# A change to a kernel

A Trainium2 kernel in Tile. Each change is traced through the code before it is run; then its result is given, and at the end why.

## The inputs

From the reference program:

~~~python
D_MODEL = 1024
BATCH = 1
SEQ = 256
DEPTH = 2
DN_HEADS = 8
DN_DK = 128
DN_DV = 128
DN_CHUNK = 64
CONV_WIDTH = 4
QK_DIM = DN_HEADS * DN_DK
V_DIM = DN_HEADS * DN_DV
N_QKV_DN = 2 * QK_DIM + V_DIM
MOBA_HEADS = 8
MOBA_HD = 64
MOBA_DIM = MOBA_HEADS * MOBA_HD
MOBA_BLOCK = 256
MOBA_TOPK = 3
MOBA_Q_CHUNK = 128
N_BUCKETS = 32
REL_MAX_DIST = 128
N_BRANCH = 2
N_IN = N_QKV_DN + V_DIM + 2 * DN_HEADS + 3 * MOBA_DIM + N_BRANCH * D_MODEL
D_FF = 2816
N_EXPERTS = 8
MOE_TOPK = 2
D_EXPERT = 3584
N_DENSE = (DEPTH + 1) // 2
N_MOE = DEPTH // 2
DEEPNORM_ALPHA = (2 * DEPTH) ** 0.25
DEEPNORM_BETA = (8 * DEPTH) ** -0.25
LN_EPS = 1e-5
RMS_EPS = 1e-6
F32 = jnp.float32
kernel_name = 'hybrid_deltanet_moba_moe_deepnorm'
_drawn_inputs = setup_inputs
def setup_inputs(seed: int = 0) -> dict:
    key = jax.random.key(seed)
    ks = jax.random.split(key, 24)
    def nrm(k, shape, scale):
        return jax.random.normal(k, shape, F32) * scale
    x = nrm(ks[0], (BATCH, SEQ, D_MODEL), 1.0)
    w_in = nrm(ks[1], (DEPTH, D_MODEL, N_IN), D_MODEL ** -0.5)
    conv_w = nrm(ks[2], (DEPTH, CONV_WIDTH, N_QKV_DN), CONV_WIDTH ** -0.5)
    a_log = jnp.log(jax.random.uniform(ks[3], (DEPTH, DN_HEADS), F32, 1.0, 16.0))
    dt = jnp.exp(jax.random.uniform(ks[4], (DEPTH, DN_HEADS), F32, math.log(1e-3), math.log(1e-1)))
    dt_bias = dt + jnp.log(-jnp.expm1(-dt))
    dn_norm_w = 1.0 + nrm(ks[5], (DEPTH, DN_DV), 0.02)
    w_up_a = nrm(ks[6], (DEPTH, V_DIM, D_MODEL), V_DIM ** -0.5)
    w_up_b = nrm(ks[7], (DEPTH, MOBA_DIM, D_MODEL), MOBA_DIM ** -0.5)
    w_o = nrm(ks[8], (DEPTH, D_MODEL, D_MODEL), DEEPNORM_BETA * D_MODEL ** -0.5)
    rel_bias = nrm(ks[9], (MOBA_HEADS, N_BUCKETS), 0.3)
    ln1_g = 1.0 + nrm(ks[10], (DEPTH, D_MODEL), 0.02)
    ln1_b = nrm(ks[11], (DEPTH, D_MODEL), 0.02)
    ln2_g = 1.0 + nrm(ks[12], (DEPTH, D_MODEL), 0.02)
    ln2_b = nrm(ks[13], (DEPTH, D_MODEL), 0.02)
    ffn_w_gate = nrm(ks[14], (N_DENSE, D_MODEL, D_FF), D_MODEL ** -0.5)
    ffn_w_up = nrm(ks[15], (N_DENSE, D_MODEL, D_FF), D_MODEL ** -0.5)
    ffn_w_down = nrm(ks[16], (N_DENSE, D_FF, D_MODEL), DEEPNORM_BETA * D_FF ** -0.5)
    router_w = nrm(ks[17], (N_MOE, D_MODEL, N_EXPERTS), D_MODEL ** -0.5)
    router_b = nrm(ks[18], (N_MOE, N_EXPERTS), 0.01)
    exp_w_gate = nrm(ks[19], (N_MOE, N_EXPERTS, D_MODEL, D_EXPERT), D_MODEL ** -0.5)
    exp_w_up = nrm(ks[20], (N_MOE, N_EXPERTS, D_MODEL, D_EXPERT), D_MODEL ** -0.5)
    exp_w_down = nrm(ks[21], (N_MOE, N_EXPERTS, D_EXPERT, D_MODEL), DEEPNORM_BETA * D_EXPERT ** -0.5)
    return {'x': x, 'w_in': w_in, 'conv_w': conv_w, 'a_log': a_log, 'dt_bias': dt_bias,
            'dn_norm_w': dn_norm_w, 'w_up_a': w_up_a, 'w_up_b': w_up_b, 'w_o': w_o,
            'rel_bias': rel_bias, 'ln1_g': ln1_g, 'ln1_b': ln1_b, 'ln2_g': ln2_g, 'ln2_b': ln2_b,
            'ffn_w_gate': ffn_w_gate, 'ffn_w_up': ffn_w_up, 'ffn_w_down': ffn_w_down,
            'router_w': router_w, 'router_b': router_b, 'exp_w_gate': exp_w_gate,
            'exp_w_up': exp_w_up, 'exp_w_down': exp_w_down}
def setup_inputs(seed=0):
    import zlib
    import numpy as np
    out = dict(_drawn_inputs(seed))
    spreads = {}
    factors = {'dn_norm_w': 5.379, 'rel_bias': 2.886, 'router_b': 4.089}
    for name, (base, spread) in spreads.items():
        noise = np.random.default_rng([zlib.crc32(name.encode()), seed]).standard_normal(out[name].shape)
        drawn = base * np.exp(spread * noise) if base else spread * noise
        out[name] = jnp.asarray(drawn.astype(out[name].dtype))
    for name, factor in factors.items():
        out[name] = (out[name] * factor).astype(out[name].dtype)
    return out
~~~

## The kernel

This version passes the check below. Parts that the changes do not touch are left out, as marked.

~~~python
import math
from collections import deque
from contextlib import ExitStack, nullcontext
import numpy as np
import concourse.bass as bass
import concourse.tile as tile
from concourse import mybir
from concourse._compat import with_exitstack
F32 = mybir.dt.float32
F32R = mybir.dt.float32r
I32 = mybir.dt.int32
AF = mybir.ActivationFunctionType
ALU = mybir.AluOpType
AX = mybir.AxisListType
PSUM = bass.MemoryType.PSUM
DRAM = bass.MemoryType.DRAM
D = 1024
S = 256
DEPTH = 2
H = 8
DFF = 2816
NE = 8
DE = 3584
NB = 32
ALPHA = (2 * DEPTH) ** 0.25
LN_EPS = 1e-5
RMS_EPS = 1e-6
NEG = -1e30
HB = 2048
TAIL = (2, 4, 4, 4, 4)
HEAVY, LIGHT = (0, 2, 4), 64
PLACES = (1, 4, 2, 5, 3, 6, 7, 8)
SCRATCH = 256
MIX_ORDER = "P0 B I0 b0 P1 I1 D0 P2 I2 D1 P3 I3 D2 q0 k0 D3 m0 b2 m1 q1 b1 k1 b3 m2 m3 v0 a0 a1 a2 a3 u0 v1 u1"
MIX_HB = 40
FFN_HB = 2 * (DFF // 256) + DFF // 256
EXP_HB = 2 * (DE // 256) + DE // 256
C_ID, C_TRI, C_IOTA, C_LT, C_SUF, C_MSK, C_L32, C_L64, C_FLIP = 0, 1, 2, 3, 4, 5, 6, 7, 8
NCONST, NKEEP = 9, 4
class Weights:
    def __init__(self, tc, pool, depth):
        self.tc, self.nc, self.pool, self.depth = tc, tc.nc, pool, depth
        self.after = deque()
        self.raw = lambda: pool.tile([128, HB], F32, name="wraw", bufs=2)
        self.rings, self.n = [self.raw], 0
        self.early, self.pieces = deque(), deque()
        self.tail = ()
        self.todo, self.ready = deque(), deque()
    def plan(self, aps):
        self.todo.extend(aps)
    def load(self, parts=1):
# ... lines 52 to 61 left out
        wh = self.pool.tile([128, HB], F32R, name="wh", bufs=3)
        wl = self.pool.tile([128, HB], F32R, name="wl", bufs=3)
        cols = [slice(i, i + step) for i in range(0, HB, step)]
# ... lines 65 to 67 left out
        cols = [slice(i, i + step) for i in range(0, HB, step)]
# ... lines 69 to 75 left out
    def fill(self):
        while self.todo and len(self.ready) < self.depth:
            self.load()
    def get(self, ahead=True):
        if not self.ready:
            self.fill()
        r = self.ready.popleft()
        if ahead:
            self.fill()
        return r
@with_exitstack
def trunk_kernel(ctx: ExitStack, tc: tile.TileContext, a, out, upto=None, dbg=None):
    nc = tc.nc
    pe, act, dve, gp = nc.tensor, nc.scalar, nc.vector, nc.gpsimd
    const = ctx.enter_context(tc.tile_pool(name="const", bufs=1))
    wpool = ctx.enter_context(tc.tile_pool(name="wpool", bufs=3))
    xpool = ctx.enter_context(tc.tile_pool(name="xpool", bufs=1))
    dram = ctx.enter_context(tc.tile_pool(name="dram", bufs=1, space=DRAM))
    W = Weights(tc, wpool, 2)
    psum = ctx.enter_context(tc.tile_pool(name="psum", bufs=1, space=PSUM))
    def bank(t="aux"):
        return psum.tile([128, 512], F32, name=t, tag=t, bufs=1 if t[:2] == "dl" else 2)
    def bank2(t):
        return bank(t).rearrange("p (g n) -> p g n", g=2)
# ... lines 100 to 105 left out
    xh = xpool.tile([128, 2, 8, 128], F32R, name="xh", tag="xh")
    X = {"l": xpool.tile([128, 2, 8, 128], F32R, name="xl", tag="xl")}
    xd = dram.tile([128, 2, D], F32, name="xd")
    act.preload_act_table_set("natural_log_exp_and_others")
    attn = ExitStack()
    mixc = attn.enter_context(tc.tile_pool(name="mixc", bufs=1))
    with tc.tile_pool(name="start", bufs=1) as st:
        xt = st.tile([128, 2, 8, 128], F32, name="xt")
        def x_in(c, k):
            nc.sync.dma_start(xt[:, c, k], a["xT"][:, c, k])
            act.activation(xh[:, c, k], xt[:, c, k], AF.Copy)
            dve.tensor_sub(X["l"][:, c, k], xt[:, c, k], xh[:, c, k])
# ... lines 118 to 124 left out
    def bcast(src, n):
        return bass.AP(tensor=src.tensor, offset=src.offset, ap=[[0, 128], [1, n]])
    cst = const.tile([128, NKEEP, 128], F32, name="cst")
    small = mixc.tile([128, 4, 8], F32, name="small")
    wab = mixc.tile([128, DEPTH, 8, 16], F32, name="wab")
    cst2 = mixc.tile([128, NCONST - NKEEP, 128], F32, name="cst2")
    cw = mixc.tile([128, DEPTH, 24, 4], F32, name="cw")
    dnw = mixc.tile([128, DEPTH], F32, name="dnw")
    id16 = mixc.tile([32, 256], F32, name="id16")
# ... lines 134 to 145 left out
    ident, tri = cst[:, C_ID], cst[:, C_TRI]
    suf_m, msk, l32, l64, flip = [cst2[:, i - NKEEP] for i in (C_SUF, C_MSK, C_L32, C_L64, C_FLIP)]
    ones = const.tile([128, 128], F32, name="ones")
    gp.memset(ones, 1.0)
    zero = const.tile([128, 8], F32R, name="zero")
    act.activation(zero, ones[:, 0:8], AF.Copy, scale=0.0)
    ones_r = mixc.tile([128, 128], F32R, name="ones_r")
    act.activation(ones_r, ones, AF.Copy)
    eps = const.tile([128, 4], F32, name="eps")
    for i, v in enumerate((RMS_EPS, 128.0 * RMS_EPS, LN_EPS, 1.0)):
        gp.memset(eps[:, i:i + 1], v)
    bb = attn.enter_context(tc.tile_pool(name="attn", bufs=1)).tile([128, H, S], F32, name="bb")
    def build_bias(wk, stage):
        oh = wk.tile([128, 384], F32, name="sc")
        nc.scalar.dma_start(oh[0:33, 0:383], a["onehot"])
        rb = wk.tile([33, H], F32, name="rb", bufs=1)
        gp.memset(rb, NEG)
        nc.scalar.dma_start(rb[0:NB, :], a["rbT"])
        pt = bank("mo")
        pe.matmul(pt[0:H, 0:383], rb, oh[0:33, 0:383], start=True, stop=True)
        tv = wk.tile([128, 384], F32, name="ptr")
        act.activation(tv[0:H, 0:383], pt[0:H, 0:383], AF.Copy)
        td = dram.tile([H, 383], F32, name="td")
# ... lines 169 to 175 left out
    def ln_exp_after(ins):
        with tc.issue_after(ins.ins):
            act.preload_act_table_set("natural_log_exp_and_others")
    def mm3(o, lh, ll, rh, rl, first, last):
        pe.matmul(o, lh, rh, start=first, stop=False)
        pe.matmul(o, lh, rl, start=False, stop=False)
        return pe.matmul(o, ll, rh, start=False, stop=last)
    def fm(wh, wl, nk, k0, nk_all, rh, rl, o, g, ncol, whole=True):
        vh = wh.rearrange("p (k n) -> p k n", n=ncol)
        vl = wl.rearrange("p (k n) -> p k n", n=ncol)
        s = slice(g * 128, (g + 1) * 128)
        for k in range(nk):
            mm3(o, vh[:, k, s], vl[:, k, s], rh(k0 + k), rl(k0 + k), whole and k0 + k == 0, whole and k0 + k == nk_all - 1)
    def tm(wh, wl, nk, k0, nk_all, lh, ll, o, n0, ncol, n):
        vh = wh.rearrange("p (k n) -> p k n", n=ncol)
        vl = wl.rearrange("p (k n) -> p k n", n=ncol)
        for k in range(nk):
            last = mm3(o, lh(k0 + k), ll(k0 + k), vh[:, k, n0:n0 + n], vl[:, k, n0:n0 + n],
                       k0 + k == 0, k0 + k == nk_all - 1)
        return last
    def layer_norm(*args, **kw):
        with tc.high_priority():
            return layer_norm_(*args, **kw)
    def layer_norm_(c, r, halves, g, b, wk, nx, pt_new=None, nat=None):
        last = []
        stt = wk.tile([128, 2, 6], F32, name="lnst", bufs=2)
# ... lines 202 to 204 left out
        mv = wk.tile([128, 2], F32, name="lnmv", bufs=2)
        dve.bn_aggr(mv, stt)
        rs = wk.tile([128, 2], F32, name="lnrs", bufs=2)
# ... lines 208 to 231 left out
    zLU = [dram.tile([8, 129, 128], F32, name=f"zLU{i}") for i in range(2)]
    dAT = [dram.tile([4, 129, 128], F32, name=f"dAT{i}") for i in range(2)]
    with tc.tile_pool(name="zero", bufs=1) as zp:
        zt = zp.tile([128, 8, 128], F32, name="zt")
# ... lines 236 to 239 left out
    def mix_layer(l, right):
        with ExitStack() as es:
            keep = es.enter_context(tc.tile_pool(name="keep", bufs=1))
            zs = [keep.tile([128, 2, S], F32, name=f"zs{p}") for p in range(4)]
            mq = [keep.tile([128, 2, S], F32, name=f"mq{p}") for p in range(2)]
            obT = [mq[p // 2][:, p % 2] for p in range(4)]
            sg = {n: keep.tile([128, 4, 2, S], F32, name=f"sg{n}") for n in "ab"}
            with ExitStack() as es1:
                wk = es1.enter_context(tc.tile_pool(name="wkA", bufs=2))
# ... lines 249 to 255 left out
            carry = right.enter_context(tc.tile_pool(name="carry", bufs=1, side="right"))
            es2 = ExitStack()
            wk = es2.enter_context(tc.tile_pool(name="wkB", bufs=2, side="right"))
# ... lines 259 to 261 left out
    def mix_a(l, wk, zs, mq, obT, sg):
        aux = bank
# ... lines 264 to 267 left out
        one = wk.tile([128, 5, 16], F32, name="scal", bufs=1)
        wabs = wk.tile([128, 8, 32], F32R, name="wabs", bufs=1)
        act.activation(wabs[:, :, 0:16], wab[:, l], AF.Copy)
        dve.tensor_sub(wabs[:, :, 16:32], wab[:, l], wabs[:, :, 0:16])
        vb = wk.tile([128, 2, 512], F32, name="vb", bufs=1)
# ... lines 273 to 279 left out
        pt = aux()
# ... lines 281 to 283 left out
        abt = wk.tile([128, 384], F32, name="sc")[0:32, 0:S]
# ... lines 285 to 291 left out
        na = wk.tile([128, 8], F32, name="na", bufs=1)
# ... lines 293 to 307 left out
        dc = wk.tile([128, 24], F32, name="dc", bufs=1)
# ... lines 309 to 311 left out
        def conv(kind, p, acc):
            wh, wl = W.get()
            cp = wk.tile([128, 2, 260], F32, name="cp")
# ... lines 315 to 325 left out
        def col_sums(o, sq):
            sp_ = wk.tile([128, 2, 2, S], F32R, name="sqs", bufs=2)
            act.activation(sp_[:, 0], sq, AF.Copy)
            dve.tensor_sub(sp_[:, 1], sq, sp_[:, 0])
            for i in range(2):
                pe.matmul(o, ones_r, sp_[:, i], start=i == 0, stop=i == 1)
        def project():
            wh, wl = W.get()
            pp = bank2("pm")
            for g2 in range(2):
                fm(wh, wl, 8, 0, 8, xkh, xkl, pp[:, g2], g2, 256)
            return pp
        def heads_pair(p):
            kq = wk.tile([128, 2, 2, S], F32, name="kqr", bufs=1)
            acc = wk.tile([128, 3, 2, S], F32, name="cacc", bufs=2)
# ... lines 341 to 345 left out
            for kind, kqi, sc, ep in ((0, 1, 128.0, 1), (1, 0, 1.0, 0)):
                sq = wk.tile([128, 2, S], F32, name="sq", bufs=2)
# ... lines 348 to 358 left out
            vn = wk.tile([128, 2, 2, 128], F32, name="vnat", bufs=2)
            act.activation(vn, pv, AF.Copy)
            vnat[p] = vn
            at0 = wk.tile([128, 2, 2, S], F32, name="at0", bufs=3)
            at1 = wk.tile([128, 2, 2, 128], F32, name="at1", bufs=3)
            AT0[p], AT1[p] = at0, at1
            for g2 in range(2):
# ... lines 366 to 370 left out
                e = wk.tile([128, 3, 128], F32, name="em")
# ... lines 372 to 390 left out
        def blocks_ap(t, m0):
            src = t[:, :, :]
            return bass.AP(tensor=src.tensor, offset=src.offset + m0 * 129 * 128,
                           ap=[[16 * 129, 32], [128, 16], [1, 16]])
        def base_inverse(p):
            ab_ = wk.tile([32, 16, 16], F32, name="bA", bufs=1)
            nc.scalar.dma_start(ab_, blocks_ap(dAT[p % 2], 0))
            lu = wk.tile([32, 2, 16, 16], F32, name="bLU", bufs=1)
            lb = lu[:, 0]
            tb = wk.tile([32, 15, 16], F32, name="bT", bufs=1)
# ... lines 401 to 410 left out
            t_ = wk.tile([128, 2, 4, 128], F32, name=f"LU{p % 2}", bufs=1)
            nc.scalar.dma_start(t_.rearrange("p l m n -> p (l m) n"), zLU[p % 2][:, 0:128].rearrange("m p n -> p m n"))
            LU[p] = t_
        def delta_pair(p):
# ... lines 415 to 418 left out
            ymt = lambda: wk.tile([128, 4, 128], F32, name=f"ym{q}", bufs=1)
# ... lines 420 to 444 left out
            w01 = wk.tile([128, 2, 2, 128], F32, name=f"w01{q}", bufs=1)
            r1 = wk.tile([128, 2, 128], F32, name=f"r1{q}", bufs=1)
# ... lines 447 to 469 left out
            dve.tensor_mul(zs[p], zs[p], sq)
        def gates(n, *ii):
            for i in ii:
                act.activation(sg[n][:, i], project(), AF.Copy)
        qk = {}
        def moba_qk(which, i):
            pp = project()
            t_ = mq[i] if which == "q" else wk.tile([128, 2, S], F32, name="mbk")
            act.activation(t_, pp, AF.Copy, scale=0.125 if which == "q" else 1.0)
            qk[which, i] = t_
        def moba_group(gi):
            qT, kT = qk["q", gi // 2][:, gi % 2], qk["k", gi // 2][:, gi % 2]
            po = aux("mo")
            for hf in range(2):
# ... lines 484 to 488 left out
                s = wk.tile([128, 384], F32, name="sc")
                dve.tensor_add(s[:, 0:256], pscore[:, 0:256], bb[:, h])
                dve.tensor_add(s[:, 256:384], pscore[:, 256:384], bb[:, h, 128:256])
                st = wk.tile([128, 3, 2], F32, name="sst")
# ... lines 493 to 503 left out
                pt = wk.tile([128, 384], F32, name="ptr")
# ... lines 505 to 510 left out
        def up_a_first(n):
            if n == 0:
                for p in range(2):
                    oa.append(split_oa(wk.tile([128, 2, 2 * S], F32R, name="oas", tag="cacc", bufs=2), zs[p]))
            for _ in range(2):
                o = bank("aux" if n else "pm")
                add_zero(o, True)
                ua.append(o.rearrange("p (g n) -> p g n", g=2))
            up_a(ua, oa, n, 0)
        def up_b(n):
            sgb = sg["b"]
            if n == 0:
                ln_exp_after(act.activation(sgb, sgb, AF.Sigmoid))
                obh = wk.tile([128, 4, S], F32R, name="obh", tag="kqr", bufs=1)
                for p in range(4):
                    if p % 2 == 0:
                        obl = wk.tile([128, 2, S], F32R, name="obl", tag="cp", bufs=2)
# ... lines 528 to 548 left out
    def mix_up(l, wk, zs, sg, ua):
        sga, sgb = sg["a"], sg["b"]
        ln_exp_after(act.activation(sga, sga, AF.Sigmoid))
        oa23 = xpool.tile([128, 2, 2, 2 * S], F32R, name="oa23", tag="xl")
        oa = [split_oa(oa23[:, p - 2], zs[p]) for p in (2, 3)]
        mx = [[wk.tile([128, 2, S], F32R, name=f"mx{i}{j}", bufs=1) for j in "hl"] for i in range(4)]
# ... lines 555 to 566 left out
        return mx
    def split_oa(t_, src):
        src = src.rearrange("p h n -> p (h n)")
        act.activation(t_[:, 0], src, AF.Copy)
        dve.tensor_sub(t_[:, 1], src, t_[:, 0])
        return t_
    def add_zero(o, first):
        pe.matmul(o, zero[:, 0:1].to_broadcast([128, 128]), zero[:, 0:1].to_broadcast([128, 512]),
                  start=first, stop=not first)
    def up_a(ua, oa, n, half):
        wh, wl = W.get()
        for g in range(4):
            fm(wh, wl, 4, 4 * half, 8, lambda k: oa[k % 4 // 2][:, 0, k % 2 * S:(k % 2 + 1) * S],
               lambda k: oa[k % 4 // 2][:, 1, k % 2 * S:(k % 2 + 1) * S], ua[2 * n + g // 2][:, g % 2], g, 512, False)
    def mix_out(l, wk, mx, right):
        if l % 2 == 0:
            X["l"] = xpool.tile([128, 2, 8, 128], F32R, name="xl", tag="xl")
        gb = wk.tile([128, 2, D], F32, name="lngb", bufs=1)
        nc.scalar.dma_start(gb[:, 0], bcast(a["ln1_g"][l], D))
        nc.scalar.dma_start(gb[:, 1], bcast(a["ln1_b"][l], D))
        x = wk.tile([128, 2, D], F32, name="xin", bufs=1)
        nc.scalar.dma_start(x, a["x"] if l == 0 else xd)
        po = [[bank(), bank(f"dl{c}")] for c in range(2)]
        def wo(w, c, n, kh):
            cs = slice(c * 128, (c + 1) * 128)
            return tm(*w, 4, kh * 4, 8, lambda k: mx[k // 2][0][:, k % 2, cs], lambda k: mx[k // 2][1][:, k % 2, cs],
                      po[c][n], 0, 512, 512)
        for kh in range(2):
            w = W.get()
            wo(w, 0, 0, kh)
            wo(w, 1, 0, kh)
        W.pieces.extend([4, 4])
        w0, w1 = W.get(), W.get(False)
        nat, res = None, None
        if l % 2 == 0:
            res = right.tile([128, 2, D], F32, name="res")
        else:
            nat = [right.tile([128, 2, D], F32R, name=f"nat{i}") for i in range(2)]
            nat.append(xpool.tile([128, 2, 8, 128], F32, name="xt32", tag="xh"))
        for c in range(2):
# ... lines 607 to 609 left out
            r = wk.tile([128, D], F32, name="lnr", bufs=2)
            def halves(hf, c=c, r=r):
                dve.scalar_tensor_tensor(r[:, hf * 512:(hf + 1) * 512], x[:, c, hf * 512:(hf + 1) * 512], ALPHA,
                                         po[c][hf], op0=ALU.mult, op1=ALU.add)
            nx = res[:, c] if l % 2 == 0 else x[:, c]
            last = layer_norm(c, r, halves, gb[:, 0], gb[:, 1], wk, nx, lambda: bank("mo"), nat)
            if nat is None:
                W.after.append(last)
                if c == 0:
                    W.fill()
        if nat is not None:
            W.after.extend((last, list(last)))
        if dbg:
            dbg(f"x{l}", res if l % 2 == 0 else x)
        return res if l % 2 == 0 else nat
    def dense(l, x):
        with ExitStack() as es:
            wk = es.enter_context(tc.tile_pool(name="wkF", bufs=2))
            gb = wk.tile([128, 2, D], F32, name="lngb2", bufs=1)
            nc.scalar.dma_start(gb[:, 0], bcast(a["ln2_g"][l], D))
            nc.scalar.dma_start(gb[:, 1], bcast(a["ln2_b"][l], D))
            nb, xl = DFF // 256, X["l"]
            hh = [wk.tile([128, 2, S], F32R, name=f"hh{i}", bufs=1) for i in range(nb)]
            hl = [wk.tile([128, 2, S], F32R, name=f"hl{i}", bufs=1) for i in range(nb)]
            wait = []
            for i in range(nb):
                w = [W.get(), W.get()]
                for c in range(2):
                    cs = slice(c * 128, (c + 1) * 128)
                    pg = bank(("pm", "pm", "aux")[(2 * i + c) % 3])
                    for hb in range(2):
                        tm(*w[hb], 4, hb * 4, 8, lambda k: xh[:, c, k], lambda k: xl[:, c, k], pg, 0, 512, 512)
                    if wait:
                        ffn_act(*wait.pop())
                    wait.append((wk, pg, hh[i][:, :, cs], hl[i][:, :, cs], "mo"))
            last = ffn_act(*wait.pop())
            ln_exp_after(last[0])
            po = [[bank(), bank(f"dl{c}")] for c in range(2)]
            def down(w, i, c):
                cs = slice(c * 128, (c + 1) * 128)
                for n in range(2):
                    tm(*w, 2, 2 * i, 2 * nb, lambda k: hh[k // 2][:, k % 2, cs], lambda k: hl[k // 2][:, k % 2, cs],
                       po[c][n], n * 512, 1024, 512)
            nt = 3
            for i in range(nb - nt):
                w = W.get()
                for c in range(2):
                    down(w, i, c)
            tail = [W.get() for _ in range(nt - 2)]
            W.pieces.extend([4, 4])
            tail += [W.get(), W.get(False)]
            for c in range(2):
                for i in range(nt):
                    down(tail[i], nb - nt + i, c)
                r = wk.tile([128, D], F32, name="lnr", bufs=2)
                def halves(hf, c=c, r=r):
                    dve.scalar_tensor_tensor(r[:, hf * 512:(hf + 1) * 512], x[:, c, hf * 512:(hf + 1) * 512],
                                             ALPHA, po[c][hf], op0=ALU.mult, op1=ALU.add)
                last = layer_norm(c, r, halves, gb[:, 0], gb[:, 1], wk, x[:, c], lambda: bank("mo"))
                W.after.append(last)
                if c == 0:
                    W.fill()
# ... lines 672 to 674 left out
    def ffn_act(wk, pg, dh, dl, t_):
        sg = wk.tile([128, 256], F32, name="sg", bufs=2)
        silu = act.activation(sg, pg[:, 0:256], AF.Silu)
        mul = dve.tensor_mul(sg, sg, pg[:, 256:512])
        pt = bank(t_).rearrange("p (g n) -> p g n", g=4)
        for j in range(2):
            pe.transpose(pt[:, j], sg[:, j * 128:(j + 1) * 128], ident)
        act.activation(dh, pt[:, 0:2], AF.Copy)
        dve.tensor_sub(dl, pt[:, 0:2], dh)
        return silu, mul
    def moe(l, nat):
        with ExitStack() as es:
            wk = es.enter_context(tc.tile_pool(name="wkE", bufs=1))
            more = [wk.tile([128, HB], F32, name="wraw2", bufs=6) for _ in range(6)]
            raw_at = lambda p, t, n=1: p.tile([128, HB], F32, name=t + "r", tag=t, bufs=n)
            W.early.append(raw_at(xpool, "xl"))
            W.early.extend(raw_at(wk, "hb", 4) for i in range(4))
            W.early.extend(more)
            flag = wk.tile([128, 1], I32, name="flag")
            spg = wk.tile([128, 8, 8], F32, name="spg")
            srt = wk.tile([128, 8, 8], F32, name="srt")
            idx = wk.tile([128, 8], I32, name="idx")
            raw2 = lambda: wk.tile([128, HB], F32, name="wraw2", bufs=6)
            router(l, nat[2], wk, spg, srt, idx, flag)
            _, order = nc.values_load_multi_w_load_instructions(
                idx[0:1, 1:8], engines=[mybir.EngineType.SP], min_val=1, max_val=NE - 1)
            def sources(first):
                for e in range(NE):
                    for i in range(EXP_HB):
                        if e == 0 and i >= first:
                            yield a["w_exp"][0, i]
                        elif e:
                            yield a["w_exp"][bass.ds(order[e - 1], 1), i].rearrange("o p n -> (o p) n")
            W.plan(sources(EXP_HB))
            nath, natl = nat[:2]
            wy = es.enter_context(tc.tile_pool(name="wkY", bufs=1))
            y = wy.tile([128, 2, D], F32, name="y")
            W.early.append(y.rearrange("p c n -> p (c n)"))
            def run(base, W, tag):
                with ExitStack() as e1:
                    w1 = e1.enter_context(tc.tile_pool(name="wkX" + tag, bufs=1))
# ... lines 716 to 718 left out
                    ys = experts(l, base, w1, nath, natl, spg, srt,
                                 lambda t, sh: wk.tile(sh, F32R, name=t, tag=t, bufs=4), y, W)
                last = finish(l, ys, W, raw_at(xpool, "xl").rearrange("p (c n) -> p c n", c=2), wk)
                if not base:
                    with tc.issue_after(last.ins):
                        for i, p in enumerate(ys):
                            act.activation(y[:, i // 2, i % 2 * 512:(i % 2 + 1) * 512], p, AF.Copy)
            run(0, W, "")
# ... lines 727 to 731 left out
    def finish(l, ys, W, gb, wk):
# ... lines 733 to 735 left out
        for c in range(2):
            with tc.high_priority() if c == 0 else nullcontext():
                stt = wk.tile([128, 2, 6], F32, name="lnst", bufs=2)
                for hf in range(2):
                    dve.bn_stats(stt[:, hf], ys[2 * c + hf])
                mv = wk.tile([128, 4], F32, name="lnmv", bufs=2)
                dve.bn_aggr(mv[:, 0:2], stt)
                act.activation(mv[:, 2:3], mv[:, 1:2], AF.Ln, bias=eps[:, 2:3])
                act.activation(mv[:, 3:4], mv[:, 2:3], AF.Exp, scale=-0.5)
                if c == 0:
                    nm = wk.tile([128, 1], F32, name="nm", bufs=1)
                    gp.tensor_scalar(nm, mv[:, 0:1], mv[:, 3:4], -1.0, op0=ALU.mult, op1=ALU.mult)
                for hf in (1, 0):
                    s = slice(hf * 512, (hf + 1) * 512)
                    z = r[:, c, s]
                    if c == 0 and hf == 1:
                        fin = act.activation(z, ys[1], AF.Identity, bias=nm[:, 0:1], scale=mv[:, 3:4])
                        gp.tensor_mul(z, z, gb[:, 0, s])
                        gp.tensor_add(z, z, gb[:, 1, s])
                    else:
                        dve.scalar_tensor_tensor(z, ys[2 * c + hf], mv[:, 0:1], gb[:, 0, s],
                                                 op0=ALU.subtract, op1=ALU.mult)
                        dve.scalar_tensor_tensor(z, z, mv[:, 3:4], gb[:, 1, s], op0=ALU.mult, op1=ALU.add)
                    nc.sync.dma_start(out[c * 128:(c + 1) * 128, s], z)
        return fin
    def router(l, xt, wk, spg, srt, idx, flag):
        sel, pos, gate = (spg[:, 2 * i:2 * i + 2] for i in range(3))
        rw = wk.tile([128, 8, 8], F32, name="rw", bufs=1)
        nc.scalar.dma_start(rw, a["router_w"])
        rbias = wk.tile([128, 8], F32, name="rbias", bufs=1)
        nc.scalar.dma_start(rbias, bcast(a["router_b"], 8))
        lt = cst[:, C_LT, 0:64].rearrange("p (e f) -> p e f", e=8)
        lg = wk.tile([128, 2, 8], F32, name="lg", bufs=1)
        pr = bank("pm")
        pp = bank("pm")
        for c in range(2):
# ... lines 772 to 774 left out
            cmp = wk.tile([128, 8, 8], F32, name="cmp", bufs=2)
            cm2 = wk.tile([128, 8, 8], F32, name="cm2", bufs=2)
# ... lines 777 to 782 left out
            rank = wk.tile([128, 8], F32, name="rank", bufs=2)
# ... lines 784 to 787 left out
            if c:
                pe.matmul(o, ones, sel[:, 0], start=False, stop=True)
            last = dve.tensor_copy(pos[:, c], o)
        with tc.issue_after(last.ins):
            for c in range(2):
                mx = wk.tile([128, 2], F32, name="mx", bufs=2)
# ... lines 794 to 802 left out
            key = wk.tile([128, 8], F32, name="key", bufs=1)
# ... lines 804 to 807 left out
            cmp = wk.tile([128, 8, 8], F32, name="cmp", bufs=2)
            cm2 = wk.tile([128, 8, 8], F32, name="cm2", bufs=2)
# ... lines 810 to 815 left out
            rank = wk.tile([128, 8], F32, name="rank", bufs=2)
# ... lines 817 to 820 left out
            for r in (slice(4, 8), slice(0, 4)):
                big = wk.tile([128, 4, 8, 8], F32, name="big", bufs=1)
# ... lines 823 to 826 left out
            top = wk.tile([128, 2], F32, name="top", bufs=1)
            dve.tensor_reduce(top[:, 0:1], srt[:, 6, 0:HEAVY[-1] + 1:2], axis=AX.X, op=ALU.max)
            dve.tensor_scalar(top[:, 1:2], srt[:, 6, 1:2], 128.0 - LIGHT, top[:, 0:1],
                              op0=ALU.add, op1=ALU.max)
            dve.tensor_copy(flag, top[:, 1:2])
    def experts(l, base, wk, nath, natl, spg, srt, hblock, y, W):
        groups = [(0,), (1, 2), (3, 4), (5, 6), (7,)]
        first, last_of = {g[0]: g for g in groups}, {g[-1]: i for i, g in enumerate(groups)}
        light = lambda e: not base and e not in HEAVY
        cols = lambda e: [(spg if e == 0 else srt)[:, 2 * i:2 * i + 2] for i in range(3)]
        hot = wk.tile([128, 2, 2, 2, 128], F32R, name="hot")
        PT, slot = {}, {e: g.index(e) for g in groups for e in g}
        P = lambda e: hot[:, 0, :, slot[e]]
        gs = wk.tile([128, NE], F32, name="gs")
        idr = wk.tile([128, 128], F32R, name="idr")
        act.activation(idr, ident, AF.Copy)
        iot = cst[:, C_IOTA]
        if base:
            iots = wk.tile([128, 2, 128], F32, name="iotb")
            dve.tensor_scalar(iots[:, 0], iot, float(base), None, op0=ALU.add)
            dve.tensor_scalar(iots[:, 1], iot, float(LIGHT), None, op0=ALU.add)
            iota = lambda e: iots[:, int(e not in HEAVY)]
        else:
            iotl = wk.tile([128, 2, LIGHT], F32, name="iotl")
            dve.tensor_copy(iotl, iot[:, None, 0:LIGHT].to_broadcast([128, 2, LIGHT]))
            iota = lambda e: iotl.rearrange("p a n -> p (a n)") if light(e) else iot
            fold = wk.tile([128, LIGHT], F32, name="fold")
            dve.tensor_add(fold, ident[:, 0:LIGHT], ident[:, LIGHT:])
        def onehot(g):
            for c in range(2):
                for e in g:
                    sel, pos, _ = cols(e)
                    last = dve.tensor_scalar(P(e)[:, c], iota(e), pos[:, c, e:e + 1], sel[:, c, e:e + 1],
                                             op0=ALU.is_equal, op1=ALU.mult)
            return last
        def onehot_t(g):
            pt = bank("mo")
            pgs = bank("mo")
            for i, e in enumerate(g):
                for c in range(2):
                    o = (i * 2 + c) * 128
                    pe.matmul(pt[:, o:o + 128], P(e)[:, c], idr, start=True, stop=True)
                    pe.matmul(pgs[:, i:i + 1], P(e)[:, c].bitcast(F32), cols(e)[2][:, c, e:e + 1],
                              start=c == 0, stop=c == 1)
            n = len(g)
            pt_ = hot[:, 1].rearrange("p c e n -> p (c e) n").rearrange("p (e c) n -> p e c n", e=2)
            act.activation(pt_[:, 0:n], pt[:, 0:n * 256].rearrange("p (e c n) -> p e c n", e=n, c=2), AF.Copy)
            for i, e in enumerate(g):
                PT[e] = pt_[:, i]
            dve.tensor_copy(gs[:, g[0]:g[0] + n], pgs[:, 0:n])
        XG = {}
        def gather(g):
            n = len(g)
            for e in g:
                t = [wk.tile([128, 8, 128], F32R, name="xgh", bufs=2)]
                XG[e] = t if light(e) else t + [wk.tile([128, 8, 128], F32R, name="xgl", bufs=2)]
            for k2 in range(4):
                for part, nat in ((0, nath), (1, natl)):
                    pt = bank("aux" if g[0] == 0 and part else "mo")
                    pt = pt[:, 0:n * 256].rearrange("p (k e n) -> p k e n", k=2, e=n)
                    for kk in range(2):
                        k = 2 * k2 + kk
                        for c in range(2):
                            pe.matmul(pt[:, kk], nat[:, c, k * 128:(k + 1) * 128], hot[:, 0, c, 0:n],
                                      start=c == 0, stop=c == 1)
                    for i, e in enumerate(g):
                        s = slice(part * LIGHT, (part + 1) * LIGHT) if light(e) else slice(0, 128)
                        dst = XG[e][0 if light(e) else part][:, 2 * k2:2 * k2 + 2, s]
                        if part == 0:
                            act.activation(dst, pt[:, :, i, s], AF.Copy)
                        else:
                            last = dve.tensor_copy(dst, pt[:, :, i, s])
            return last
        if not base:
            W.early.append(wk.tile([128, HB], F32, name="ohlr", tag="ohl"))
        if W.after:
            W.after[-1].append(onehot(groups[0]))
            W.after.append([gather(groups[0])])
        else:
            onehot(groups[0])
            gather(groups[0])
        nb = DE // 256
        hb4, hb8 = [], []
        def hidden(pg, e):
            if light(e):
                i = len(hb8) % 8
                hb8.append(hb8[-1] if i else hblock("hb", [128, 8, 2, 128]))
                ht = hb8[-1][:, i]
                hts.append(ht)
                return light_act(pg, ht)
            i = len(hb4) % 4
            hb4.append(hb4[-1] if i else hblock("hb", [128, 4, 2, 256]))
            ht = [hb4[-1][:, i, j].rearrange("p (a n) -> p a n", a=2) for j in range(2)]
            hts.append(ht)
            return ffn_act(wk, pg, ht[0], ht[1], "dl1")
        def light_act(pg, ht):
            ev = wk.tile([128, 4, 128], F32, name="sg", bufs=2)
            act.activation(ev, pg.rearrange("p (j n) -> p j n", j=4), AF.Copy)
            pt = bank("dl1")[:, 0:4 * LIGHT].rearrange("p (j n) -> p j n", j=4)
            for j in range(4):
                pe.matmul(pt[:, j], ev[:, j], fold, start=True, stop=True)
            sg = ev[:, 0].rearrange("p (a n) -> p a n", a=2)
            silu = act.activation(sg, pt[:, 0:2], AF.Silu)
            mul = dve.tensor_mul(sg, sg, pt[:, 2:4])
            act.activation(ht[:, :, 0:LIGHT], sg, AF.Copy)
            dve.tensor_sub(ht[:, :, LIGHT:], sg, ht[:, :, 0:LIGHT])
            return silu, mul
        def tml(w, nk, k0, nk_all, st, o, n0, ncol):
            v = [t.rearrange("p (k n) -> p k n", n=ncol) for t in w]
            for k in range(nk):
                for i in range(2):
                    pe.matmul(o, st(k0 + k), v[i][:, k, n0:n0 + 512], start=k0 + k == i == 0,
                              stop=k0 + k == nk_all - 1 and i == 1)
        for e in range(NE):
            xg = XG.pop(e)
            hts, pgs = [], []
            for i in range(nb):
                pg = bank(("pm", "pm", "dl0")[(e * nb + i) % 3])
                for hb in range(2):
                    if light(e):
                        tml(W.get(), 4, hb * 4, 8, lambda k: xg[0][:, k], pg, 0, 512)
                    else:
                        tm(*W.get(), 4, hb * 4, 8, lambda k: xg[0][:, k], lambda k: xg[1][:, k], pg, 0, 512, 512)
                if i:
                    silu = hidden(pgs[i - 1], e)
                pgs.append(pg)
                if e in first and i == 2:
                    onehot_t(first[e])
                if e == base == 0 and i == nb - 2:
                    assert not W.early
                    gp.tensor_add(y, nath.bitcast(F32), natl.bitcast(F32))
                    act.activation(y, y, AF.Copy, scale=ALPHA)
                if e in last_of and e < NE - 1 and i == 3:
                    with tc.issue_after(silu[1].ins):
                        onehot(groups[last_of[e] + 1])
            silu = hidden(pgs[-1], e)
            if e == NE - 1:
                ln_exp_after(silu[0])
            if e in last_of and e < NE - 1:
                gather(groups[last_of[e] + 1])
            if e == NE - 1:
                ys = [bank(t) for t in ("mo", "mo", "pm", "pm")]
                for i, p in enumerate(ys):
                    pe.matmul(p, ident, y[:, i // 2, i % 2 * 512:(i % 2 + 1) * 512], start=True, stop=False)
            po = [bank() for n in range(2)]
            for i in range(nb):
                w = W.get()
                for n in range(2):
                    if light(e):
                        tml(w, 2, 2 * i, 2 * nb, lambda k: hts[k // 2][:, k % 2], po[n], n * 512, 1024)
                    else:
                        tm(*w, 2, 2 * i, 2 * nb, lambda k: hts[k // 2][0][:, k % 2], lambda k: hts[k // 2][1][:, k % 2],
                           po[n], n * 512, 1024, 512)
            ohl = wk.tile([128, 2, 2, 512], F32R, name="ohl", tag="ohl")
            oh, ol = ohl[:, 0], ohl[:, 1]
            for n in range(2):
                act.activation(oh[:, n], po[n], AF.Copy, scale=gs[:, e:e + 1])
                dve.scalar_tensor_tensor(ol[:, n], po[n], gs[:, e:e + 1], oh[:, n].bitcast(F32),
                                         op0=ALU.mult, op1=ALU.subtract)
            for c in range(2):
                for n in range(2):
                    pt = ys[2 * c + n] if e == NE - 1 else bank("mo")
                    pe.matmul(pt, PT[e][:, c], oh[:, n], start=e < NE - 1, stop=False)
                    pe.matmul(pt, PT[e][:, c], ol[:, n], start=False, stop=True)
                    if e < NE - 1:
                        yc = y[:, c, n * 512:(n + 1) * 512]
                        dve.tensor_add(yc, yc, pt)
        return ys
    for l in range(DEPTH):
        with ExitStack() as right:
            carry = mix_layer(l, right)
            if l == DEPTH - 1 or upto in ("a", "mix"):
                attn.close()
            if upto in ("a", "mix"):
# ... lines 1001 to 1008 left out
def _buckets():
    n = np.maximum(255 - np.arange(383), 0)
    nf = np.maximum(n, 1).astype(np.float32)
    large = 16 + (np.log(nf / np.float32(16)) / np.float32(math.log(128 / 16)) * np.float32(16)).astype(np.int32)
    return np.where(n < 16, n, np.minimum(large, NB - 1))
def _constants():
# ... lines 1015 to 1028 left out
    c[:, C_LT, 0:64] = (e[None, :] < e[:, None]).reshape(1, 64)
    oh = np.zeros((33, 383), np.float32)
    b = _buckets()
    m = np.arange(383)
    oh[b[:256], m[:256]] = 1.0
    oh[32, 256:] = 1.0
    id16 = np.broadcast_to(np.eye(16, dtype=np.float32).reshape(1, 256), (32, 256)).copy()
    return c, oh, id16
def _kblock(w, c0, n, k0=0, nk=8):
    return w[k0 * 128:(k0 + nk) * 128, c0:c0 + n].reshape(nk, 128, n).transpose(1, 0, 2).reshape(128, nk * n)
def layout(inputs):
    g = {k: np.asarray(v) for k, v in inputs.items()}
    c, oh, id16 = _constants()
    mix = np.empty((DEPTH, MIX_HB, 128, HB), np.float32)
    wab = np.empty((DEPTH, 128, 8, 16), np.float32)
    Q, K, V, Z, AB = 0, 1024, 2048, 3072, 4096
    MQ, MK, MV, GA, GB = 4112, 4624, 5136, 5648, 6672
    for l in range(DEPTH):
# ... lines 1047 to 1050 left out
        for st in MIX_ORDER.split():
            i = int(st[1:] or 0)
            if st[0] in "uv":
                seq.append(_kblock(g["w_up_" + "ab"[st[0] == "v"]][l], 512 * i, 512, 0, 4))
            seq.extend(_kblock(w, o + 256 * i, 256) for o in at.get(st[0], ()))
        seq.extend(_kblock(g["w_up_a"][l], 512 * n, 512, 4, 4) for n in range(2))
        seq.extend(_kblock(g["w_o"][l], 512 * n, 512, 4 * h, 4) for n in range(2) for h in range(2))
        assert len(seq) == MIX_HB
        for i, b in enumerate(seq):
            mix[l, i] = b
    def ffn(wg, wu, wd, dst):
        nb = wg.shape[1] // 256
        v = dst[:2 * nb].reshape(nb, 2, 128, 4, 2, 256)
        v[:, :, :, :, 0] = wg.reshape(2, 4, 128, nb, 256).transpose(3, 0, 2, 1, 4)
        v[:, :, :, :, 1] = wu.reshape(2, 4, 128, nb, 256).transpose(3, 0, 2, 1, 4)
        dst[2 * nb:] = wd.reshape(nb, 2, 128, 1024).transpose(0, 2, 1, 3).reshape(nb, 128, HB)
    wf = np.empty((FFN_HB, 128, HB), np.float32)
    ffn(g["ffn_w_gate"][0], g["ffn_w_up"][0], g["ffn_w_down"][0], wf)
    we = np.empty((NE, EXP_HB, 128, HB), np.float32)
    for e in range(NE):
        ffn(g["exp_w_gate"][0, e], g["exp_w_up"][0, e], g["exp_w_down"][0, e], we[e])
    x = g["x"][0]
    return {
        "xT": np.ascontiguousarray(x.T.reshape(8, 128, 2, 128).transpose(1, 2, 0, 3)),
        "x": np.ascontiguousarray(x.reshape(2, 128, D).transpose(1, 0, 2)),
        "w_mix": mix, "w_ab": wab, "w_ffn": wf, "w_exp": we, "consts": c, "onehot": oh, "id16": id16,
        "conv": np.ascontiguousarray(g["conv_w"].reshape(DEPTH, 4, 24, 128).transpose(3, 0, 2, 1)),
        "dnw": np.ascontiguousarray(g["dn_norm_w"].T),
# ... lines 1079 to 1083 left out
def kernel(**inputs):
# ... lines 1085 to 1089 left out
    for name, arr in layout(inputs).items():
        arr = np.ascontiguousarray(arr)
        arrays[f"in_{name}"] = arr
        aps[name] = nc.dram_tensor(f"in_{name}", arr.shape, mybir.dt.from_np(arr.dtype), kind="ExternalInput").ap()
    out = nc.dram_tensor("out_0_dram", (S, D), F32, kind="ExternalOutput").ap()
# ... lines 1095 to 1099 left out
~~~

## The check

Each version is built for the chip and then run in the instruction-level simulator with its race detector on. The run must end, and the outputs must be finite and agree with the reference within bounds. A version can fail by a data race, a semaphore race, a deadlock, NaN or inf, wrong values, a read of memory that it has not written, or a refusal by the build. The simulator fills memory that was never written with NaN and refuses most reads of bytes that still belong to an earlier tile. Tile gives a tile its slot at its first write; tiles of one tag take their slots in the order in which the code first writes them, while other ready work may be reordered; a deadlock over slots is found when the kernel is built.

## Change 1, to the kernel above

~~~diff
--- before.py
+++ after.py
@@ -676,7 +676,7 @@
         sg = wk.tile([128, 256], F32, name="sg", bufs=2)
         silu = act.activation(sg, pg[:, 0:256], AF.Silu)
         mul = dve.tensor_mul(sg, sg, pg[:, 256:512])
-        pt = bank(t_).rearrange("p (g n) -> p g n", g=4)
+        pt = (bank(t_) if isinstance(t_, str) else t_).rearrange("p (g n) -> p g n", g=4)
         for j in range(2):
             pe.transpose(pt[:, j], sg[:, j * 128:(j + 1) * 128], ident)
         act.activation(dh, pt[:, 0:2], AF.Copy)
@@ -859,31 +859,36 @@
                     last = dve.tensor_scalar(P(e)[:, c], iota(e), pos[:, c, e:e + 1], sel[:, c, e:e + 1],
                                              op0=ALU.is_equal, op1=ALU.mult)
             return last
+        def gates(g):
+            n, pgs = len(g), aux[0]
+            for i, e in enumerate(g):
+                for c in range(2):
+                    pe.matmul(pgs[:, i:i + 1], P(e)[:, c].bitcast(F32), cols(e)[2][:, c, e:e + 1],
+                              start=c == 0, stop=c == 1)
+            dve.tensor_copy(gs[:, g[0]:g[0] + n], pgs[:, 0:n])
         def onehot_t(g):
-            pt = bank("mo")
-            pgs = bank("mo")
+            n, pt = len(g), aux[0]
             for i, e in enumerate(g):
                 for c in range(2):
                     o = (i * 2 + c) * 128
                     pe.matmul(pt[:, o:o + 128], P(e)[:, c], idr, start=True, stop=True)
-                    pe.matmul(pgs[:, i:i + 1], P(e)[:, c].bitcast(F32), cols(e)[2][:, c, e:e + 1],
-                              start=c == 0, stop=c == 1)
-            n = len(g)
             pt_ = hot[:, 1].rearrange("p c e n -> p (c e) n").rearrange("p (e c) n -> p e c n", e=2)
             act.activation(pt_[:, 0:n], pt[:, 0:n * 256].rearrange("p (e c n) -> p e c n", e=n, c=2), AF.Copy)
             for i, e in enumerate(g):
                 PT[e] = pt_[:, i]
-            dve.tensor_copy(gs[:, g[0]:g[0] + n], pgs[:, 0:n])
         XG = {}
-        def gather(g):
-            n = len(g)
+        ys = [bank(t) for t in ("aux", "aux", "dl0", "dl1")]
+        pgb, aux = [bank("pm"), bank("pm"), bank("mo")], [bank("mo")]
+        def gather(g, free):
+            n, turn = len(g), 0
             for e in g:
                 t = [wk.tile([128, 8, 128], F32R, name="xgh", bufs=2)]
                 XG[e] = t if light(e) else t + [wk.tile([128, 8, 128], F32R, name="xgl", bufs=2)]
             for k2 in range(4):
                 for part, nat in ((0, nath), (1, natl)):
-                    pt = bank("aux" if g[0] == 0 and part else "mo")
-                    pt = pt[:, 0:n * 256].rearrange("p (k e n) -> p k e n", k=2, e=n)
+                    pt = free[turn % len(free)][:, 0:n * 256]
+                    turn += 1
+                    pt = pt.rearrange("p (k e n) -> p k e n", k=2, e=n)
                     for kk in range(2):
                         k = 2 * k2 + kk
                         for c in range(2):
@@ -892,8 +897,8 @@
                     for i, e in enumerate(g):
                         s = slice(part * LIGHT, (part + 1) * LIGHT) if light(e) else slice(0, 128)
                         dst = XG[e][0 if light(e) else part][:, 2 * k2:2 * k2 + 2, s]
-                        if part == 0:
-                            act.activation(dst, pt[:, :, i, s], AF.Copy)
+                        if part == 0 or g[0]:
+                            last = act.activation(dst, pt[:, :, i, s], AF.Copy)
                         else:
                             last = dve.tensor_copy(dst, pt[:, :, i, s])
             return last
@@ -901,35 +906,38 @@
             W.early.append(wk.tile([128, HB], F32, name="ohlr", tag="ohl"))
         if W.after:
             W.after[-1].append(onehot(groups[0]))
-            W.after.append([gather(groups[0])])
+            W.after.append([gather(groups[0], pgb + aux)])
         else:
             onehot(groups[0])
-            gather(groups[0])
+            gather(groups[0], pgb + aux)
         nb = DE // 256
         hb4, hb8 = [], []
-        def hidden(pg, e):
+        def hidden(pg, e, i):
             if light(e):
-                i = len(hb8) % 8
-                hb8.append(hb8[-1] if i else hblock("hb", [128, 8, 2, 128]))
-                ht = hb8[-1][:, i]
-                hts.append(ht)
-                return light_act(pg, ht)
+                return light_act(pg, i)
             i = len(hb4) % 4
             hb4.append(hb4[-1] if i else hblock("hb", [128, 4, 2, 256]))
             ht = [hb4[-1][:, i, j].rearrange("p (a n) -> p a n", a=2) for j in range(2)]
             hts.append(ht)
-            return ffn_act(wk, pg, ht[0], ht[1], "dl1")
-        def light_act(pg, ht):
+            return ffn_act(wk, pg, ht[0], ht[1], aux[0])
+        def light_act(pg, i):
+            if i % 2 == 0:
+                j = len(hb8) % 4
+                hb8.append(hb8[-1] if j else hblock("hb", [128, 4, 2, 2, 128]))
+                hts.extend(hb8[-1][:, j, b] for b in range(2))
             ev = wk.tile([128, 4, 128], F32, name="sg", bufs=2)
-            act.activation(ev, pg.rearrange("p (j n) -> p j n", j=4), AF.Copy)
-            pt = bank("dl1")[:, 0:4 * LIGHT].rearrange("p (j n) -> p j n", j=4)
+            last = act.activation(ev, pg.rearrange("p (j n) -> p j n", j=4), AF.Copy)
+            pt = aux[0].rearrange("p (b j n) -> p b j n", b=2, j=4)
             for j in range(4):
-                pe.matmul(pt[:, j], ev[:, j], fold, start=True, stop=True)
-            sg = ev[:, 0].rearrange("p (a n) -> p a n", a=2)
-            silu = act.activation(sg, pt[:, 0:2], AF.Silu)
-            mul = dve.tensor_mul(sg, sg, pt[:, 2:4])
-            act.activation(ht[:, :, 0:LIGHT], sg, AF.Copy)
-            dve.tensor_sub(ht[:, :, LIGHT:], sg, ht[:, :, 0:LIGHT])
+                pe.matmul(pt[:, i % 2, j], ev[:, j], fold, start=True, stop=True)
+            if i % 2 == 0:
+                return last, last
+            ht = hb8[-1][:, (len(hb8) - 1) % 4]
+            sg = wk.tile([128, 2, 2, LIGHT], F32, name="sgl", bufs=2)
+            silu = act.activation(sg, pt[:, :, 0:2], AF.Silu)
+            mul = dve.tensor_mul(sg, sg, pt[:, :, 2:4])
+            act.activation(ht[:, :, :, 0:LIGHT], sg, AF.Copy)
+            dve.tensor_sub(ht[:, :, :, LIGHT:], sg, ht[:, :, :, 0:LIGHT])
             return silu, mul
         def tml(w, nk, k0, nk_all, st, o, n0, ncol):
             v = [t.rearrange("p (k n) -> p k n", n=ncol) for t in w]
@@ -941,34 +949,36 @@
             xg = XG.pop(e)
             hts, pgs = [], []
             for i in range(nb):
-                pg = bank(("pm", "pm", "dl0")[(e * nb + i) % 3])
+                pg = pgb[i % 3]
                 for hb in range(2):
                     if light(e):
                         tml(W.get(), 4, hb * 4, 8, lambda k: xg[0][:, k], pg, 0, 512)
                     else:
                         tm(*W.get(), 4, hb * 4, 8, lambda k: xg[0][:, k], lambda k: xg[1][:, k], pg, 0, 512, 512)
                 if i:
-                    silu = hidden(pgs[i - 1], e)
+                    silu = hidden(pgs[i - 1], e, i - 1)
                 pgs.append(pg)
                 if e in first and i == 2:
+                    gates(first[e])
+                if e in first and i == 4:
                     onehot_t(first[e])
                 if e == base == 0 and i == nb - 2:
                     assert not W.early
                     gp.tensor_add(y, nath.bitcast(F32), natl.bitcast(F32))
                     act.activation(y, y, AF.Copy, scale=ALPHA)
-                if e in last_of and e < NE - 1 and i == 3:
+                if e in last_of and e < NE - 1 and i == 6:
                     with tc.issue_after(silu[1].ins):
                         onehot(groups[last_of[e] + 1])
-            silu = hidden(pgs[-1], e)
+            silu = hidden(pgs[-1], e, nb - 1)
             if e == NE - 1:
                 ln_exp_after(silu[0])
+            x_, po = pgb[(nb - 1) % 3], [pgb[nb % 3], pgb[(nb + 1) % 3]]
+            pgb = [x_] + po
             if e in last_of and e < NE - 1:
-                gather(groups[last_of[e] + 1])
+                gather(groups[last_of[e] + 1], aux + [x_])
             if e == NE - 1:
-                ys = [bank(t) for t in ("mo", "mo", "pm", "pm")]
                 for i, p in enumerate(ys):
-                    pe.matmul(p, ident, y[:, i // 2, i % 2 * 512:(i % 2 + 1) * 512], start=True, stop=False)
-            po = [bank() for n in range(2)]
+                    pe.matmul(p, ident, y[:, i // 2, i % 2 * 512:(i % 2 + 1) * 512], start=False, stop=False)
             for i in range(nb):
                 w = W.get()
                 for n in range(2):
@@ -985,12 +995,9 @@
                                          op0=ALU.mult, op1=ALU.subtract)
             for c in range(2):
                 for n in range(2):
-                    pt = ys[2 * c + n] if e == NE - 1 else bank("mo")
-                    pe.matmul(pt, PT[e][:, c], oh[:, n], start=e < NE - 1, stop=False)
-                    pe.matmul(pt, PT[e][:, c], ol[:, n], start=False, stop=True)
-                    if e < NE - 1:
-                        yc = y[:, c, n * 512:(n + 1) * 512]
-                        dve.tensor_add(yc, yc, pt)
+                    pt = ys[2 * c + n]
+                    pe.matmul(pt, PT[e][:, c], oh[:, n], start=e == 0, stop=False)
+                    pe.matmul(pt, PT[e][:, c], ol[:, n], start=False, stop=e == NE - 1)
         return ys
     for l in range(DEPTH):
         with ExitStack() as right:
~~~

### Trace

1. Hunks in order.
 - `ffn_act`: `t_` may be a bank tile instead of a tag.
 - `gates` is split from `onehot_t`; both use `aux[0]`, a "mo" bank.
 - `ys` is created at the start from aux, aux, dl0, dl1; `pgb` is pm, pm, mo; `aux` is the other mo.
 - `gather` rotates over banks passed as `free`; its part 1 moves to ACT when `g[0]` is not 0.
 - `hidden`/`light_act` take `i`, work in pairs of blocks, change the "hb" shape to `[128, 4, 2, 2, 128]`, and add a tag "sgl".
 - The expert loop uses `pgb[i % 3]`, and moves `onehot_t` to i == 4 and `onehot` to i == 6. `x_`/`po` rotate.
 - The tail accumulates all experts in `ys`, with `start=e == 0` and `stop=e == NE - 1`. `y` is no longer added to per expert.

2. PSUM count. The tags are aux 2, mo 2, pm 2, dl0 1, dl1 1, which makes 8 banks of 2 KiB. `ys` takes four, `pgb` three, `aux` one. No printed line of `experts` calls `bank` again, so no further request can block behind a held bank. Slots are given at first write: the first gather writes turn 0 pm, 1 pm, 2 mo (`pgb[2]`), 3 mo (`aux[0]`). `ys` is first written at the end of e = 0.

3. Rotation of `pgb`. Trip i = 0 fills bank 0. Trip 1 fills bank 1 and then reads bank 0 in `hidden(pgs[0], e, 0)`. Trip 3 refills bank 0 after that read in program order, so Tile makes the write wait. Trip 13 fills bank 1, so `x_` = bank 1 and `po` = [bank 2, bank 0]. Bank 2 was last read for i = 11 and bank 0 for i = 12. `gather` into `x_` comes after `hidden(pgs[-1], ...)`. The new `pgb` is `[x_] + po`; the next expert's trip 1 overwrites `po[0]` behind its `oh`/`ol` readers. This holds.

4. Does anything land in `aux[0]` between the two halves of a light pair? Even i writes `pt[:, 0, j]`, odd i writes `pt[:, 1, j]`, and the silu follows the odd one. `gates` at i == 2 follows `hidden(..., 1)`; `onehot_t` at i == 4 follows `hidden(..., 3)`; `gather` follows `hidden(..., 13)`. All three come after an odd index. Their writes begin at column 0, which the silu and multiply read, so they wait for both. Each `fold` matmul is a complete group, so cleared has_written bits do no harm to data already there.

5. Accumulation in `ys`. At e = 0 the `oh` matmul with `start=True` clears the whole bank's bits, as the Trainium skill's PSUM page says of `first_mm`. Every later matmul, the ident one at e = 7 included, has `start=False` and adds over the same 512 columns and 128 partitions. No other group shares those banks. `y` is read only at e = 7; the value read there is written at e = 0, i = 12, or for the base run by the copies after the first `finish`. Values hold.

6. Pair layout. A "hb" block is 4·2·2·128 = 2048 elements; the old one was 8·2·128 = 2048. `hts.extend(hb8[-1][:, j, b] ...)` gives two `[128, 2, 128]` views per pair, so 7 pairs give 14 entries. New blocks begin at entries 0 and 8 as before, so the order of "hb" requests is unchanged. A hand count of live "hb" blocks around e = 2 comes out tighter than the four slots: a partly used light block and heavy block both stay open. The order and sizes are the same on both sides, so this change adds nothing there.

7. Order of `hot`. For group (0,): `gates` reads `hot[:, 0]` at i = 2, `onehot_t` at i = 4, and `onehot` of the next group rewrites it at i = 6. `silu[1]` there comes from index 5, the DVE multiply in both branches. At e = 7 `silu[0]` comes from index 13, a real Silu. `last` in `gather` is set on every path. ACT reading PSUM and writing F32R in SBUF is legal, as is the DVE multiply with one PSUM input.

8. Space for "sgl". `sg = wk.tile([128, 2, 2, LIGHT], F32, name="sgl", bufs=2)` is 256·4 = 1024 bytes per slot and 2048 for two. The tag is new, in the wkX pool. The old code put this result inside `ev[:, 0]` at no cost; `ev` keeps its 2 KiB "sg" slots. Do 2 KiB fit? Bytes per partition of everything printed that is live then:
 - xpool xh + xl: 16384.
 - wpool wraw 2, wh 3, wl 3, each 8192: 65536.
 - const cst 2048, ones 512, zero 32, eps 32: 2624.
 - nath and natl, 8192 each: 16384.
 - wkE wraw2 6·8192 = 49152, hb 4·8192 = 32768.
 - Printed small wkE tiles (spg, srt, rw 256 each; cmp, cm2 512 each; big 1024; the rest 32 to 128 each): about 3392.
 - y: 8192.
 - wkX before the change: hot 4096, gs 32, idr 512, iotl 512, fold 256, xgh 8192, xgl 8192, sg 4096, ohl 8192: 34080.
 
 The sum is 228512.

9. Against the limit. The Trainium skill's SBUF page gives 224 KiB active per partition, 229376 bytes, and about 208 KiB when the descriptor scratch is reserved. The passing kernel already sums to 228512, so here the scratch cannot be taken off in full, and about 864 bytes are free. With "sgl" the total is 230560, which is 1184 bytes above the physical size.

10. Is something counted that is not live? `attn.close()` removes mixc and bb before the last layer's experts. The "carry" pool is entered on `right`, which spans the expert call, and mix_out takes `nat` from its `right` argument; the call is in a left-out line. "wraw2" has six slots in wkE, which stays open throughout `moe`; "wkY" and "wkX" nest inside it. Does the change free any SBUF? Every SBUF tag stays. Left-out lines of `router`, `run` and `finish` can only add. A rule that let tags with different lifetimes share bytes would undo the sum, but same-tag slots of maximum size are what Tile reserves.

11. Weighing. Bank rotation, pairing, accumulation and ordering all close on printed lines. The only thing that follows through to a failure is the new "sgl" tag: it overfills SBUF by about 1.2 KiB, which would be met at allocation, before any instruction runs. Its weakness is that the small tiles and the `carry` binding are partly inferred and the margin is about one kilobyte. The forecast is a refusal by the build for lack of space.

Verdict before the run: the build refuses it (chance of passing: 33 in 100).

### Result

The version was refused by the build.

~~~text
ValueError: Not enough space for pool "wkX" with 35.28125 kb per partition, max_allocated=0 in MemoryType.SB. There was 33.71875 kb per partition left
  Pool allocated at kernel.py:715
  line 1103, in kernel: trunk_kernel(tc, aps, out)
~~~

## Trying a fix

Step 8 names it: two 1024-byte slots of tag "sgl" lift its wkX sum from 34080 to 36128 bytes, the message's 35.28125 kb, against 33.71875 kb left. One slot would still overflow. The result must reuse odd `ev`, whose last readers, the `fold` matmuls, precede the silu.

~~~diff
--- before.py
+++ after.py
@@ -934,5 +934,5 @@
                 return last, last
             ht = hb8[-1][:, (len(hb8) - 1) % 4]
-            sg = wk.tile([128, 2, 2, LIGHT], F32, name="sgl", bufs=2)
+            sg = ev[:, 0:2].rearrange("p b (a n) -> p b a n", a=2)
             silu = act.activation(sg, pt[:, :, 0:2], AF.Silu)
             mul = dve.tensor_mul(sg, sg, pt[:, :, 2:4])
~~~

Without "sgl" the pool needs 33.28125 kb, 448 bytes under the room left. The view `ev[:, 0:2]` holds the same 256 elements, and the silu already depends on the `fold` matmuls that read `ev`. The risk is the four "hb" slots at e = 2: early `down` matmuls must free a block, and `po` now shares banks with `pgs`. Those banks are free after the multiplies, which need no "hb" slot, so passing is likely. Chance of passing: 80 in 100.

The patched version passed the check.

The run confirms that the wkX pool fits and the version passes the check; it was not run on a chip. The patch cures the fault by removing the new tag, and gives up no part of the change: only the place of one temporary moves. The try's "must reuse odd `ev`" is too strong: a tile of these 1024 bytes under the tag "sg" would add no bytes to the pool either. The forecast's worry about the "hb" slots at e = 2 did not come true, but its account of how a block is freed is reasoning that this run does not show.

## Why change 1 failed

The deciding rule is that the slots of all tags in a pool, each `bufs` times its tile size, must fit the space left on a partition; the message states that space and the printed shapes give the sizes. Before the change the multiply's result lay in `ev[:, 0]`, inside a "sg" slot already paid for, and the small room left sufficed.

On a chip. The build refuses this version, so no program exists and nothing reaches a chip.

The trace in hindsight. Step 8 decided the case, and the trace's verdict was right.

Step 9 is false in "about 864 bytes are free" and "1184 bytes above the physical size": the refusal implies 448 spare before the change and 1600 missing after it. Step 11 makes the same error in "by about 1.2 KiB", where 1600 bytes are missing. Both figures stood on the 229376-byte limit and on a total, 228512, with partly seen small tiles; outside wkX it counted 194432, which falls 416 bytes short of what that limit and the reported room imply.

Step 10 leaned on the left-out call of `mix_out` for `carry`; the result settles the doubt about space. Step 4 is false in "column 0, which the silu and multiply read": only the silu reads column 0, and `pt[:, :, 2:4]` gives the multiply columns 128 to 255 and 384 to 511, so the two columns at most that `gates` writes do not meet its read. Tile still orders two engines on one bank of a tile, and this has no part in the refusal. Step 6 compares only the order and sizes of the "hb" blocks and leaves out that `po` now shares banks with `pgs`; the passing build met no deadlock there. Its "New blocks begin at entries 0 and 8" is false at e = 3: `hb8` is not reset between experts, so there they begin at entries 2 and 10, on both sides alike. Step 5 is false in "`y` is read only at e = 7": `act.activation(y, y, AF.Copy, scale=ALPHA)` also reads it at e = 0, i = 12, and before that `y` serves through `W.early` as a buffer for a weight block, which leaves the accumulation in `ys` as described. The patched version keeps the bank rotation and pairing of steps 3 to 7 unchanged.

To carry over. When a change adds a tag to a pool, enlarges the largest tile of a tag or raises its `bufs`, multiply the bytes per partition of each tag's largest tile by its `bufs`, and compare the pool's sum with the space left. A temporary moved out of an existing tile into a tile of a new tag is no longer free.
